# A change to a kernel

A Trainium2 kernel in Tile. Each change is traced through the code before it is run; then its result is given, and at the end why.

## The inputs

From the reference program:

~~~python
D_MODEL = 1024
BATCH = 1
SEQ = 1024
DEPTH = 1
CHUNK = 64
D_POOL = D_MODEL // 2
POOL_WINDOWS = (2, 4, 8, 16)
POOL_GROUPS = len(POOL_WINDOWS)
POOL_GC = D_POOL // POOL_GROUPS
D_MLSTM = D_MODEL // 2
N_HEADS = 4
HEAD_DIM = D_MLSTM // N_HEADS
CONV_K = 4
N_GROUPS = 4
EXPERTS_PER_GROUP = 8
N_EXPERTS = N_GROUPS * EXPERTS_PER_GROUP
TOP_K = 2
D_EXPERT = D_MODEL // 2
MOE_BLOCK = 128
EPS = 1e-6
SPLIT_SIZES = (D_POOL, D_MLSTM, D_MLSTM, D_MLSTM, D_MLSTM, N_HEADS, N_HEADS, D_MODEL, D_MODEL)
N_IN = sum(SPLIT_SIZES)
kernel_name = "hybrid_pool_mlstm_hmoe_block"
_drawn_inputs = setup_inputs
def setup_inputs(seed: int = 0) -> dict:
    key = jax.random.key(seed)
    ks = jax.random.split(key, 24)
    nrm = jax.random.normal
    f32 = jnp.float32
    x = nrm(ks[0], (BATCH, SEQ, D_MODEL), f32)
    g_mix = 1.0 + 0.1 * nrm(ks[1], (DEPTH, D_MODEL), f32)
    w_in = nrm(ks[2], (DEPTH, D_MODEL, N_IN), f32) * D_MODEL ** -0.5
    b_i = 0.1 * nrm(ks[3], (DEPTH, N_HEADS), f32)
    b_f = jnp.linspace(3.0, 6.0, N_HEADS, dtype=f32)[None] + 0.1 * nrm(ks[4], (DEPTH, N_HEADS), f32)
    b_if = jnp.concatenate([b_i, b_f], axis=-1)
    conv_q = nrm(ks[5], (DEPTH, CONV_K, D_MLSTM), f32) * CONV_K ** -0.5
    conv_k = nrm(ks[6], (DEPTH, CONV_K, D_MLSTM), f32) * CONV_K ** -0.5
    g_head = 1.0 + 0.1 * nrm(ks[7], (DEPTH, D_MLSTM), f32)
    w_pool = nrm(ks[8], (DEPTH, POOL_GROUPS, POOL_GC, POOL_GC), f32) * POOL_GC ** -0.5
    pool_scale = 1.0 + 0.1 * nrm(ks[9], (DEPTH, D_POOL), f32)
    w_br_a = nrm(ks[10], (DEPTH, D_POOL, D_MODEL), f32) * D_POOL ** -0.5
    w_br_b = nrm(ks[11], (DEPTH, D_MLSTM, D_MODEL), f32) * D_MLSTM ** -0.5
    w_out = nrm(ks[12], (DEPTH, D_MODEL, D_MODEL), f32) * D_MODEL ** -0.5
    g_ffn = 1.0 + 0.1 * nrm(ks[13], (DEPTH, D_MODEL), f32)
    w_rg = nrm(ks[14], (DEPTH, D_MODEL, N_GROUPS), f32) * D_MODEL ** -0.5
    b_rg = 0.01 * nrm(ks[15], (DEPTH, N_GROUPS), f32)
    w_re = nrm(ks[16], (DEPTH, D_MODEL, N_EXPERTS), f32) * D_MODEL ** -0.5
    b_re = 0.01 * nrm(ks[17], (DEPTH, N_EXPERTS), f32)
    w_e_gate = nrm(ks[18], (DEPTH, N_EXPERTS, D_MODEL, D_EXPERT), f32) * D_MODEL ** -0.5
    w_e_up = nrm(ks[19], (DEPTH, N_EXPERTS, D_MODEL, D_EXPERT), f32) * D_MODEL ** -0.5
    w_e_down = nrm(ks[20], (DEPTH, N_EXPERTS, D_EXPERT, D_MODEL), f32) * D_EXPERT ** -0.5
    g_final = 1.0 + 0.1 * nrm(ks[21], (D_MODEL,), f32)
    return {"x": x, "g_mix": g_mix, "w_in": w_in, "b_if": b_if, "conv_q": conv_q,
            "conv_k": conv_k, "g_head": g_head, "w_pool": w_pool, "pool_scale": pool_scale,
            "w_br_a": w_br_a, "w_br_b": w_br_b, "w_out": w_out, "g_ffn": g_ffn,
            "w_rg": w_rg, "b_rg": b_rg, "w_re": w_re, "b_re": b_re, "w_e_gate": w_e_gate,
            "w_e_up": w_e_up, "w_e_down": w_e_down, "g_final": g_final}
def setup_inputs(seed=0):
    import zlib
    import numpy as np
    out = dict(_drawn_inputs(seed))
    spreads = {}
    factors = {'b_rg': 42.114, 'b_re': 6.237}
    for name, (base, spread) in spreads.items():
        noise = np.random.default_rng([zlib.crc32(name.encode()), seed]).standard_normal(out[name].shape)
        drawn = base * np.exp(spread * noise) if base else spread * noise
        out[name] = __import__('jax').numpy.asarray(drawn.astype(out[name].dtype))
    for name, factor in factors.items():
        out[name] = (out[name] * factor).astype(out[name].dtype)
    return out
~~~

## The kernel

This version passes the check below. Parts that the changes do not touch are left out, as marked.

~~~python
from collections import deque
from contextlib import ExitStack
import concourse.bass as bass
import concourse.tile as tile
from concourse import mybir
from concourse.bass import ds
from concourse.masks import make_identity
from concourse._compat import with_exitstack
F32 = mybir.dt.float32
F32R = mybir.dt.float32r
BF = mybir.dt.bfloat16
I32 = mybir.dt.int32
U32 = mybir.dt.uint32
AF = mybir.ActivationFunctionType
OP = mybir.AluOpType
AX = mybir.AxisListType
P = 128
S = 1024
D = 1024
KT = D // P
TT = S // P
HS = 512
TH = HS // P
DP = 512
H = 4
DH = 128
NE = 32
NG = 4
EG = 8
FE = 512
EPS = 1e-6
BIG = 65536.0
NEG = -1.0e30
C_U, C_Q, C_K, C_V, C_O, C_I, C_F, C_GA, C_GB = 0, 512, 1024, 1536, 2048, 2560, 2564, 2568, 3592
# ... lines 35 to 39 left out
):
    nc = tc.nc
    dbg = dbg or (lambda name, ap: None)
    PSUM = bass.MemoryType.PSUM
    xf = x.rearrange("b s d -> (b s) d")
    of = out.rearrange("b s d -> (b s) d")
# ... lines 46 to 48 left out
    cp = ctx.enter_context(tc.tile_pool(name="cp", bufs=1))
    dram = ctx.enter_context(tc.tile_pool(name="dram", bufs=1, space=bass.MemoryType.DRAM))
    xtd = dram.tile([S, D], F32, name="xtd")
    x1d = dram.tile([HS, D], F32, name="x1d")
    yd = dram.tile([2 * S, D], F32, name="yd")
    def bcast(row, n):
        return bass.AP(tensor=row.tensor, offset=row.offset, ap=[[0, P], [1, n]])
    identf = cp.tile([P, P], F32, name="identf")
    iotaf = cp.tile([P, P], F32, name="iotaf")
    pcol = cp.tile([P, 1], F32, name="pcol")
    onesf = cp.tile([P, NE], F32, name="onesf")
    gates = cp.tile([P, TT, 2], F32, name="gates")
    eids = cp.tile([P, TT, 2], F32, name="eids")
    ranks = cp.tile([P, TT, 2], F32, name="ranks")
    src = cp.tile([P, NE], I32, name="src")
    dst = cp.tile([P, NE], I32, name="dst")
    nov_i = cp.tile([1, 1], I32, name="nov_i")
    dn = ctx.enter_context(ExitStack())
    cd = dn.enter_context(tc.tile_pool(name="cd", bufs=1))
    sm = dn.enter_context(tc.tile_pool(name="sm", bufs=2))
    wp = dn.enter_context(tc.tile_pool(name="wp", bufs=2))
    bxs = ctx.enter_context(ExitStack())
    rp = ctx.enter_context(tc.tile_pool(name="rp", bufs=2, side="right"))
    b8 = ctx.enter_context(tc.tile_pool(name="b8", bufs=4, side="right"))
    bx = bxs.enter_context(tc.tile_pool(name="bx", bufs=6))
    pt = bxs.enter_context(tc.tile_pool(name="pt", bufs=1))
    phs = ctx.enter_context(ExitStack())
    ph = phs.enter_context(tc.tile_pool(name="ph", bufs=1, side="right"))
    pp = dn.enter_context(tc.tile_pool(name="pp", bufs=1, space=PSUM))
    st = {"tk": 0, "every": 4}
    def blk(shape, dt, name):
        return b8.tile(shape, dt, name=name, tag="b8")
    def bl2(shape, dt, name):
        return rp.tile(shape, dt, name=name, tag="b2")
    def blx(shape, dt, name):
        return bx.tile(shape, dt, name=name, tag="bx")
    def t2(shape, dt, name):
        return pt.tile(shape, dt, name=name, tag="t2", bufs=6)
    def t4(t, shape, name, pool=rp, tag="t4"):
        if t % 2 == 0:
            st[tag + name] = pool.tile([P, 2] + shape[1:], F32, name=f"{name}{t}", tag=tag)
        return st[tag + name][:, t % 2]
    def acc(shape, name):
        return pp.tile(shape, F32, name=name, tag="acc", bufs=4)
    def mps(shape, name):
        return pp.tile(shape, F32, name=name, tag="mps", bufs=4)
    xr = [blk([P, 2, D], F32, f"xr{t}") for t in range(2)]
    xr = [xr[t // 2][:, t % 2, :] for t in range(TH)]
    gmixb = cd.tile([P, D], F32, name="gmixb", tag="gb", bufs=2)
    raw0 = [wp.tile([P, 4, 256], F32, name=f"raw0{kh}", tag="raw", bufs=3) for kh in range(2)]
    def vo_src(n, ch, kh):
        c0 = (C_V if n == 0 else C_O) + ch * 256
        return w_in[kh * HS:(kh + 1) * HS, c0:c0 + 256].rearrange("(k p) c -> p k c", p=P)
# ... lines 102 to 108 left out
    epsc = cd.tile([P, 2], F32, name="epsc")
# ... lines 110 to 112 left out
    identb = ph.tile([P, P], BF, name="identb")
    jp = t2([P, P], I32, "jp")
    nc.gpsimd.iota(jp, pattern=[[1, P]], base=0, channel_multiplier=-1)
    maskn = ph.tile([P, P], BF, name="maskn")
    ustrict = cd.tile([P, P], BF, name="ustrict")
    onesb = cd.tile([P, P], BF, name="onesb")
# ... lines 119 to 121 left out
    pcol_i = cd.tile([P, 1], I32, name="pcol_i")
    nc.gpsimd.iota(pcol_i, pattern=[[0, 1]], base=0, channel_multiplier=1)
    gheadb = ph.tile([P, DP], F32, name="gheadb")
    chn = cd.tile([P, 44], F32, name="chn")
    chv = ph.tile([44, P], F32, name="chv")
    bi = ph.tile([H, 2], F32, name="bi")
    wr = cd.tile([P, KT, NG + NE], F32, name="wr")
    brb = cd.tile([P, NG + NE], F32, name="brb")
    def consts():
        nc.gpsimd.tensor_copy(identb, identf)
        nc.gpsimd.tensor_scalar(maskn, jp, 0.0, NEG, op0=OP.is_lt, op1=OP.mult)
        nc.gpsimd.tensor_scalar(ustrict, jp, 0.0, None, op0=OP.is_gt)
        nc.gpsimd.tensor_copy(iotaf, iota_i)
        nc.gpsimd.tensor_copy(pcol, pcol_i)
        nc.gpsimd.memset(onesf, 1.0)
        for g in range(4):
            nc.gpsimd.tensor_scalar(rcnt[:, g, :], iotaf[:, 0:16], 1.0, float(2 ** (g + 1)), op0=OP.add, op1=OP.min)
    def late_consts():
        for n, sr in ((0, conv_q), (1, conv_k)):
            nc.sync.dma_start(chv[16 * n:16 * n + 16], sr[0].rearrange("j (c p) -> (j c) p", p=P))
        nc.sync.dma_start(chv[32:36], pool_scale[0].rearrange("(c p) -> c p", p=P))
        nc.sync.dma_start(chv[36:44], g_ffn[0].rearrange("(c p) -> c p", p=P))
        nc.sync.dma_start(gheadb, bcast(g_head[0], DP))
        tpc = mps([P, 44], "tpc")
        nc.tensor.transpose(tpc, chv, identf[0:44, 0:44])
        nc.vector.tensor_scalar(chn[:, 0:32], tpc[:, 0:32], 0.5, None, op0=OP.mult)
        nc.vector.tensor_copy(chn[:, 32:44], tpc[:, 32:44])
    for n in range(2):
        nc.sync.dma_start(bi[:, n:n + 1], b_if[0, n * H:(n + 1) * H].rearrange("(h o) -> h o", o=1))
    rcnt = ph.tile([P, 4, 16], F32, name="rcnt")
    def late_consts2():
        wpl_r = t2([P, 4, P], F32, "wplr")
        nc.sync.dma_start(wpl_r, w_pool[0].rearrange("g c d -> c g d"))
        split(wpl_h, wpl_l, wpl_r)
        nc.vector.tensor_scalar(gheadb, gheadb, 0.5, None, op0=OP.mult)
        nc.vector.reciprocal(rcnt, rcnt)
    rst = ph.tile([H, P], F32, name="rst")
    nc.vector.memset(rst, 1.0)
    zhist = ph.tile([P, 8, 3], F32, name="zhist")
    nc.gpsimd.memset(zhist, 0.0)
    uhist = ph.tile([P, 4, 16], F32, name="uhist")
    nc.gpsimd.memset(uhist, 0.0)
    mprev = ph.tile([H, 1], F32, name="mprev")
    nc.gpsimd.memset(mprev, 0.0)
    ohr = cd.tile([P, TT, 2, P], BF, name="ohr")
    enc = cd.tile([P, TT, 2, 3, NE], BF, name="enc")
    nc.gpsimd.memset(enc, 0.0)
    tp1 = cd.tile([P, TT], F32, name="tp1")
    for t in range(TT):
        nc.gpsimd.memset(tp1[:, t:t + 1], float((t + 1) * P))
    prevsum = cd.tile([P, NE], BF, name="prevsum")
    nc.gpsimd.memset(prevsum, 0.0)
    def m2(shape, name):
        return ph.tile(shape, F32, name=name, tag="m2", bufs=5)
    def rsqrt(out_ap, v, shape, pool_name, fast=False, explog=False):
        y = sm.tile(shape, F32, name=pool_name + "y", tag="ny" + str(shape[1]))
        a = sm.tile(shape, F32, name=pool_name + "a", tag="na" + str(shape[1]))
        ti = sm.tile(shape, I32, name=pool_name + "i", tag="ni" + str(shape[1]))
# ... lines 180 to 193 left out
    def split(hi, lo, src):
        nc.scalar.activation(hi, src, AF.Copy)
        nc.vector.tensor_tensor(lo, src, hi.bitcast(F32), op=OP.subtract)
    def wpiece(src, shape, name, raw=None):
        if raw is None:
            raw = wp.tile([P] + shape, F32, name=name + "r", tag="raw", bufs=3)
            nc.sync.dma_start(raw, src)
        hi = wp.tile([P] + shape, F32R, name=name + "h", tag="whi", bufs=2)
        lo = wp.tile([P] + shape, F32R, name=name + "l", tag="wlo", bufs=2)
        split(hi, lo, raw)
        return hi, lo
    def wcol(w, c0, nk, name):
        return wpiece(w.rearrange("(k p) c -> p k c", p=P)[:, :, c0:c0 + P], [nk, P], name)
    wpl_h = ph.tile([P, 4, P], F32R, name="wpl_h")
    wpl_l = ph.tile([P, 4, P], F32R, name="wpl_l")
    def mm3(o, ah, al, bh, bl, first, last):
        nc.tensor.matmul(o, ah, bh, start=first, stop=False)
        nc.tensor.matmul(o, ah, bl, start=False, stop=False)
        nc.tensor.matmul(o, al, bh, start=False, stop=last)
    queue = deque()
    def bg(*items):
        queue.extend(items)
    def tick():
        st["tk"] += 1
        if queue and st["tk"] >= st["every"]:
            st["tk"] = 0
            c = queue.popleft()
            c[0](*c[1:])
    def flush():
        while queue:
            c = queue.popleft()
            c[0](*c[1:])
    man = ctx.enter_context(ExitStack())
    man.enter_context(tc.manual_schedule(engines={mybir.EngineType.PE}))
    def p0(hf, t):
        g = hf * TH + t
        if t == 0:
            if hf:
                st["gmix"] = cd.tile([P, D], F32, name="gmixb1", tag="gb", bufs=2)
# ... lines 233 to 239 left out
        else:
            xt = wp.tile([P, D], F32, name=f"x{g}", tag="raw", bufs=3)
            nc.sync.dma_start(xt, xf[g * P:(g + 1) * P])
        xn = t4(t, [P, D], f"xn{hf}")
        ss = sm.tile([P, 1], F32, name=f"ss{g}", tag="ss")
        nc.scalar.activation(xn, xt, AF.Square, accum_out=ss)
        rs = sm.tile([P, 1], F32, name=f"rs{g}", tag="rs")
# ... lines 247 to 249 left out
        else:
            r0_ = sm.tile([P, 1], F32, name=f"r0{g}", tag="ny1")
            a0 = sm.tile([P, 1], F32, name=f"a0{g}", tag="na1")
# ... lines 253 to 257 left out
            eng.scalar_tensor_tensor(rs, a0, 1.5, r0_, op0=OP.add, op1=OP.mult)
        if hf == 0 and t % 2:
            xm = blk([P, D], F32, f"xm{g}")
            nc.gpsimd.tensor_tensor(xm, xt, st["gmix"], op=OP.mult)
# ... lines 262 to 264 left out
        for i in range(2):
# ... lines 266 to 269 left out
            split(st["hh", hf][i][:, :, t * P:(t + 1) * P], st["hl", hf][i][:, :, t * P:(t + 1) * P], tp)
    def zT(hf, o, piece, mid=()):
        wh, wl = piece
        hh, hl = st["hh", hf], st["hl", hf]
        for k in range(KT):
            mm3(o, wh[:, k, :], wl[:, k, :], hh[k // 4][:, k % 4, :], hl[k // 4][:, k % 4, :], k == 0, k == KT - 1)
            tick()
            for km, c in mid:
                if km == k:
                    c[0](*c[1:])
    def u_if(hf):
        raw = ph.tile([P, KT, 8], F32, name=f"ifr{hf}", tag="ifr", bufs=1)
        nc.sync.dma_start(raw, w_in.rearrange("(k p) c -> p k c", p=P)[:, :, C_I:C_I + 8])
        ifh = wp.tile([P, KT, P], F32R, name=f"ifh{hf}", tag="whi", bufs=2)
        ifl = wp.tile([P, KT, P], F32R, name=f"ifl{hf}", tag="wlo", bufs=2)
# ... lines 285 to 305 left out
        rows = ph.tile([P, HS], F32, name=f"rows{hf}", tag="rows")
        if hf == 0:
            nc.gpsimd.memset(rows, 0.0)
        r_s = ph.tile([H, HS], F32, name=f"r_s{hf}", tag="r_s")
# ... lines 310 to 320 left out
    def u_cols(hf):
# ... lines 322 to 325 left out
        acol = ph.tile([P, TH, H], F32, name=f"acol{hf}", tag="acol")
        nc.vector.tensor_copy(acol, ctp[:, :, 0:H])
        ecol = ph.tile([P, TH, 68], F32, name=f"ecol{hf}", tag="ecol")
        nc.scalar.activation(ecol, ctp[:, :, 32:100], AF.Exp)
        wst = ph.tile([P, TH, H], F32, name=f"wst{hf}", tag="wst")
        nc.vector.tensor_scalar(wst, ecol[:, :, 64:68], DH ** -0.5, None, op0=OP.mult)
        wint = ph.tile([P, TH, H], F32, name=f"wint{hf}", tag="wint")
        nc.vector.tensor_copy(wint, ecol[:, :, 0:H])
        st["acol"], st["ecol"], st["wst"], st["wint"] = acol, ecol, wst, wint
    def u_dec(hf):
        decp = mps([P, TH * H], f"decp{hf}")
        nc.tensor.matmul(decp, identf[:, P - 1:P].to_broadcast([P, P]), st["wint"].rearrange("p c h -> p (c h)"),
                         start=True, stop=True)
        dec = ph.tile([P, TH, H], F32, name=f"dec{hf}", tag="dec")
        nc.vector.tensor_copy(dec.rearrange("p c h -> p (c h)"), decp)
        st["dec"] = dec
    def u_qk(hf, n, h):
        if n == 0 and h == 0:
            st["qk"] = [bl2([P, H, HS], F32, f"q{hf}"), bl2([P, H, HS], F32, f"k{hf}")]
        o = acc([P, HS], f"z{hf}{n}{h}")
# ... lines 346 to 352 left out
        def wj(j):
            c = 16 * n + 4 * j + h
            return chn[:, c:c + 1]
# ... lines 356 to 361 left out
    def u_vo(hf, n, ch, lead=False):
# ... lines 363 to 370 left out
        o = [acc([P, 2, 256], f"vo{hf}{n}{ch}{i}") for i in range(2)]
        def part(kh, t, piece):
            wh, wl = piece
            ts = slice(t * P, (t + 1) * P)
            for k in range(4):
                mm3(o[t // 2][:, t % 2, :], hh[kh][:, k, ts], hl[kh][:, k, ts], wh[:, k, :], wl[:, k, :],
                    kh == 0 and k == 0 and t % 2 == 0, kh == 1 and k == 3 and t % 2 == 1)
                if k % 2:
                    tick()
# ... lines 380 to 393 left out
        else:
            for kh in range(2):
                piece = wpiece(vo_src(n, ch, kh), [4, 256], f"wv{hf}{n}{ch}{kh}")
                for t in range(TH):
                    part(kh, t, piece)
        for i in range(2):
            if n == 0:
# ... lines 401 to 409 left out
    def ml_w(hf, c):
        g = hf * TH + c
        cs = slice(c * P, (c + 1) * P)
        wps = mps([P, H, P], f"wps{g}")
        nc.tensor.matmul(wps, identb, maskn[:, None, :].to_broadcast([P, H, P]), start=True, stop=False)
        for h in range(H):
            nc.tensor.matmul(wps[:, h, :], identf[0:H, h:h + 1].to_broadcast([H, P]), st["r"][:, cs],
                             start=False, stop=h == H - 1)
        wgt = m2([P, H, P], f"wgt{g}")
        for h in range(H):
            nc.scalar.activation(wgt[:, h, :], wps[:, h, :], AF.Exp, bias=st["acol"][:, c, h:h + 1])
        st["wgt", c] = wgt
    def ml_s(hf, c):
        g = hf * TH + c
        cs = slice(c * P, (c + 1) * P)
        qT, kT = st["qk"]
        sps = mps([P, H, P], f"sps{g}")
        for h in range(H):
            nc.tensor.matmul(sps[:, h, :], kT[:, h, cs], qT[:, h, cs], start=True, stop=True)
        pm = m2([P, H, P], f"pm{g}")
        nc.vector.scalar_tensor_tensor(pm, sps, DH ** -0.5, st["wgt", c], op0=OP.mult, op1=OP.mult)
        st["pm", c] = pm
    def ml_k(hf, c):
        g = hf * TH + c
        cs = slice(c * P, (c + 1) * P)
        qT, kT = st["qk"]
        ktp = mps([P, H, P], f"ktp{g}")
        for h in range(H):
            nc.tensor.transpose(ktp[:, h, :], kT[:, h, cs], identf)
        kw = m2([P, H, P], f"kw{g}")
        nc.vector.tensor_tensor(kw, ktp, st["wst"][:, c, :][:, :, None].to_broadcast([P, H, P]), op=OP.mult)
        st["kw", c] = kw
    def ml_n(hf, c, h2):
# ... lines 443 to 450 left out
        if g:
            C_prev = st["C", g - 1]
            ep = mps([P, 2, 256], f"ep{g}{h2}")
            for i in range(2):
                h = 2 * h2 + i
                nc.tensor.matmul(ep[:, i, 0:129], qT[:, h, cs], C_prev[:, h, 0:129], start=True, stop=True)
            nc.vector.tensor_tensor(nm[:, hs2, 0:129], ep[:, :, 0:129],
                                    wint[:, c, hs2][:, :, None].to_broadcast([P, 2, 129]), op=OP.mult)
        itp = mps([P, 2, 256], f"itp{g}{h2}")
        for i in range(2):
            h = 2 * h2 + i
            nc.tensor.matmul(itp[:, i, 0:129], pm[:, h, :], v1[:, c, h, 0:129], start=True, stop=True)
        if g:
            nc.vector.tensor_tensor(nm[:, hs2, 0:129], nm[:, hs2, 0:129], itp[:, :, 0:129], op=OP.add)
        else:
            nc.vector.tensor_copy(nm[:, hs2, 0:129], itp[:, :, 0:129])
    def ml_u(hf, c, h2):
# ... lines 468 to 470 left out
        if h2 == 0:
            st["C", g] = ph.tile([P, H, 130], F32, name=f"C{g}", tag="C", bufs=2)
        C_new = st["C", g]
        cps = mps([P, 2, 256], f"cps{g}{h2}")
        for i in range(2):
            h = 2 * h2 + i
            nc.tensor.matmul(cps[:, i, 0:129], kw[:, h, :], v1[:, c, h, 0:129], start=True, stop=True)
        for i in range(2):
            h = 2 * h2 + i
# ... lines 480 to 484 left out
    def ml_h(hf, c):
        g = hf * TH + c
        nm = st["nm", c]
        sb = ph.tile([P, H, 6], F32, name=f"st{g}", tag="st", bufs=2)
        mv = ph.tile([P, H, 2], F32, name=f"mv{g}", tag="mv", bufs=2)
# ... lines 490 to 494 left out
        den = ph.tile([P, H, 1], F32, name=f"den{g}", tag="den", bufs=2)
# ... lines 496 to 498 left out
        vr = ph.tile([P, H], F32, name=f"vr{g}", tag="vr", bufs=2)
# ... lines 500 to 502 left out
        sc = ph.tile([P, H], F32, name=f"sc{g}", tag="sc", bufs=2)
# ... lines 504 to 511 left out
    def ml_c(hf, c):
        g = hf * TH + c
        cs = slice(c * P, (c + 1) * P)
        if c == 0:
            st["hmh"] = blx([P, H, HS], F32R, f"hmh{hf}")
            st["hml"] = blx([P, H, HS], F32R, f"hml{hf}")
        hps = mps([P, H, P], f"hps{g}")
        for h in range(H):
            nc.tensor.transpose(hps[:, h, :], st["hm", c][:, h, :], identf)
        split(st["hmh"][:, :, cs], st["hml"][:, :, cs], hps)
# ... lines 522 to 547 left out
    def u_po(hf, g):
        dh, dl = st["d", g]
        po = acc([P, HS], f"po{hf}{g}")
        mm3(po, wpl_h[:, g, :], wpl_l[:, g, :], dh, dl, True, True)
        psc = chn[:, 32 + g:33 + g]
        plh, pll = st["plh"], st["pll"]
        nc.scalar.activation(plh[:, g, :], po, AF.Copy, scale=psc)
        nc.vector.scalar_tensor_tensor(pll[:, g, :], po, psc, plh[:, g, :].bitcast(F32), op0=OP.mult, op1=OP.subtract)
    def branch(o, piece, j, sh, sl):
        wh, wl = piece
        for k in range(4):
            mm3(o, wh[:, k, j * P:(j + 1) * P], wl[:, k, j * P:(j + 1) * P], sh[:, k, :], sl[:, k, :], k == 0, k == 3)
            tick()
    def brpiece(w, c, name):
        return wpiece(w[:, c * 256:(c + 1) * 256].rearrange("(k p) c -> p k c", p=P), [4, 256], name)
# ... lines 563 to 594 left out
    def perm(ap):
        return ap.rearrange("p (c q k) -> p c k q", c=2, k=4)
    def p4_start(hf):
        st["gffn"] = cd.tile([P, D], F32, name=f"gffnb{hf}", tag="gb", bufs=2)
# ... lines 599 to 605 left out
        if hf:
            st["gffnp"] = cd.tile([P, D], F32, name="gffnp", tag="gb", bufs=2)
            nc.gpsimd.tensor_copy(st["gffnp"].rearrange("p (c k q) -> p c k q", c=2, k=4), perm(st["gffn"]))
            x1p = [r1.tile([P, 2, D], F32, name=f"x1{hf}{i}") for i in range(2)]
# ... lines 610 to 616 left out
        st["ssq"] = sm.tile([P, TH, 2], F32, name=f"ssq{hf}", tag="ssq", bufs=1)
    def finish(hf, t, ch, o):
        g = hf * TH + t
        x1 = st["x1", hf][t]
        xs = x1[:, ch * 512:(ch + 1) * 512]
        nc.vector.scalar_tensor_tensor(xs, o, 0.5, xs, op0=OP.mult, op1=OP.add)
        sq = sm.tile([P, 512], BF, name=f"fsq{g}{ch}", tag="fsq", bufs=1)
        nc.scalar.activation(sq, xs, AF.Square, accum_out=st["ssq"][:, t, ch:ch + 1])
        if ch == 1 and hf == 0:
            nc.sync.dma_start(x1d[g * P:(g + 1) * P], x1)
    def rt_tr(hf, t, k2):
        g = hf * TH + t
        if k2 == 0:
            if not hf:
                st["xT", t] = t4(t, [P, KT, P], f"xqT{hf}")
            elif t == 1:
                st["xT", t] = wp.tile([P, KT, P], F32, name=f"xqT{g}", tag="raw", bufs=3)
            else:
                st["xT", t] = cd.tile([P, KT, P], F32, name=f"xqT{g}", tag="gb", bufs=2)
# ... lines 636 to 639 left out
    def rt_lg(gr, t):
        hf, t0, n = gr
        if t == t0:
            st["lp", t0] = pp.tile([P, n, NG + NE], F32, name=f"lp{hf}{t0}", tag="acc", bufs=4)
        for k in range(KT):
            nc.tensor.matmul(st["lp", t0][:, t - t0, :], st["xT", t][:, k, :], wr[:, k, :], start=k == 0, stop=k == KT - 1)
    def wo_src(ch, kk):
        return w_out[kk * 256:(kk + 1) * 256, ch * 512:(ch + 1) * 512].rearrange("(k p) c -> p k c", p=P)
    def wo_piece(hf, ch, kk, n=0):
        return wpiece(wo_src(ch, kk), [2, 512], f"wo{hf}{ch}{kk}{n}")
    def wo_mm(hf, ch, kk, piece, t, first, last):
        if first:
            st["oo", t] = acc([P, 512], f"wo{hf}{ch}{t}")
        wh, wl = piece
        ts = slice(t * P, (t + 1) * P)
        for k in range(2):
            k8 = 2 * kk + k
            mm3(st["oo", t], st["mgh", k8 // 4][:, k8 % 4, ts], st["mgl", k8 // 4][:, k8 % 4, ts],
                wh[:, k, :], wl[:, k, :], first and k == 0, last and k == 1)
            if hf:
                tick()
        if last:
            finish(hf, t, ch, st["oo", t])
    def b3(ap, shape):
        return ap.to_broadcast(shape)
    def drain(*gens):
        gens = list(gens)
        while gens:
            for g in list(gens):
                if next(g, g) is g:
                    gens.remove(g)
    def rt_rs(gr):
        hf, t0, n = gr
        ssq = st["ssq"]
        rv = sm.tile([P, n], F32, name=f"frv{hf}{t0}", tag=f"frv{hf * t0}", bufs=1)
        nc.vector.tensor_tensor(rv, ssq[:, t0:t0 + n, 0], ssq[:, t0:t0 + n, 1], op=OP.add)
        nc.vector.tensor_scalar(rv, rv, 1.0 / D, EPS, op0=OP.mult, op1=OP.add)
        rs = sm.tile([P, n], F32, name=f"frs{hf}{t0}", tag=f"frs{hf * t0}", bufs=1)
        rsqrt(rs, rv, [P, n], f"fn{hf}{t0}", explog=False)
        for t in range(n):
            st["rs", t0 + t] = rs[:, t:t + 1]
# ... lines 681 to 696 left out
    def half_tile(gr, shape, dt, name):
        hf, t0, n = gr
        if t0 == 0:
            st[name] = sm.tile([P, TH] + shape, dt, name=f"{name}{hf}", tag=name, bufs=1)
        return st[name][:, t0:t0 + n]
# ... lines 702 to 752 left out
    def rt_rank_mm(gr):
        hf, t0, n = gr
        both = st["rt", t0][5]
        rp = mps([P, n, NE], f"rp{hf}{t0}")
        for t in range(n):
            nc.tensor.matmul(rp[:, t, :], onesb, prevsum, start=True, stop=False)
            for t_ in range(t):
                nc.tensor.matmul(rp[:, t, :], onesb, both[:, t_, :], start=False, stop=False)
            nc.tensor.matmul(rp[:, t, :], ustrict, both[:, t, :], start=False, stop=True)
        st["rp", t0] = rp
    def rt_enc(gr, act=False):
        hf, t0, n = gr
        hg = slice(hf * TH + t0, hf * TH + t0 + n)
        eh, both = st["rt", t0][4:]
        if act:
            nc.scalar.activation(enc[:, hg, :, 0, :], eh, AF.Copy, scale=pcol)
            nc.scalar.activation(enc[:, hg, :, 2, :], eh, AF.Copy, scale=float((hf * TH + t0 + 1) * P))
            nc.scalar.activation(enc[:, hg, 1, 1, :], eh[:, :, 1, :], AF.Copy)
            return
        nc.vector.tensor_scalar(enc[:, hg, :, 0, :], eh, pcol, None, op0=OP.mult)
        nc.vector.tensor_tensor(enc[:, hg, :, 2, :], eh, b3(tp1[:, hg, None, None], [P, n, 2, NE]), op=OP.mult)
        nc.vector.tensor_copy(enc[:, hg, 1, 1, :], eh[:, :, 1, :])
    def rt_prev(gr):
        hf, t0, n = gr
        for t in range(n):
            nc.vector.tensor_tensor(prevsum, prevsum, st["rt", t0][5][:, t, :], op=OP.add)
            yield
    def rt_rank(gr):
        hf, t0, n = gr
        hg = slice(hf * TH + t0, hf * TH + t0 + n)
        eh = st["rt", t0][4]
        rj = half_tile(gr, [2, NE], F32, "rj")
        nc.vector.tensor_tensor(rj, eh, b3(st["rp", t0][:, :, None, :], [P, n, 2, NE]), op=OP.mult)
        yield
        nc.vector.reduce_sum(ranks[:, hg, :], rj, axis=AX.X)
        yield
        nc.vector.tensor_tensor(ohr[:, hg], b3(iotaf[:, None, None, :], [P, n, 2, P]), b3(ranks[:, hg, :, None], [P, n, 2, P]),
                                op=OP.is_equal)
    def rt_xq(gr, t, pool=()):
        hf = gr[0]
        g = hf * TH + t
        xq = wp.tile([P, 2, 4, P], F32, name=f"xq{g}", tag="raw", bufs=3) if hf else t4(t, [P, 2, 4, P], f"xq{hf}")
# ... lines 795 to 808 left out
    def rt_gate(hf):
# ... lines 810 to 812 left out
        ng = sm.tile([P, n, 4], F32, name=f"ng{hf}", tag="ng", bufs=1)
        ge = sm.tile([P, n, NG], F32, name=f"ge{hf}", tag="ge", bufs=1)
# ... lines 815 to 828 left out
    RING = (("t4", 2, 0), ("b2", 1, 0), ("r0", 3, 1), ("b2", 1, 0), ("r1", 6, 1), ("b8", 4, 2))
    ring = [(tag, pool) for tag, n, pool in RING for _ in range(n)]
    RA = len(ring)
    raws = {}
    order = []
    for e in range(NE + 1):
        if e < NE:
            order += [(e, c) for c in range(4)]
        if e:
            order += [(e - 1, 4), (e - 1, 5)]
    where = {ec: n for n, ec in enumerate(order)}
    def rawslot(n, shape, name):
        tag, pool = ring[n % RA]
        pool = rp if pool == 0 else b8 if pool == 2 else r0 if tag == "r0" else r1
        return pool.tile(shape, F32, name=name, tag=tag, bufs=2 if pool is rp else dict((a, b) for a, b, _ in RING)[tag])
    def load(n, q=nc.sync):
        e, c = order[n]
        if c < 4:
            w = w_gate if c < 2 else w_up
            srcap = w[e, (c % 2) * 512:(c % 2) * 512 + 512, :].rearrange("(p k) f -> p k f", k=4)
            raws[n] = raws.get(n) or rawslot(n, [P, 4, FE], f"rw{n}")
        else:
            srcap = w_down[e, (c - 4) * 256:(c - 4) * 256 + 256, :].rearrange("(p k) f -> p k f", k=2)
            raws[n] = raws.get(n) or rawslot(n, [P, 4, FE], f"rw{n}")
        dst_ = raws[n] if c < 4 else raws[n].rearrange("p a b -> p (a b)").rearrange("p (a b) -> p a b", a=2)
        q.dma_start(dst_, srcap)
    def run(*calls):
        for c in calls:
            c[0](*c[1:])
    for hf in range(2):
# ... lines 859 to 863 left out
        if hf == 0:
            u_vo(0, 0, 0, True)
            consts()
            run(vo[1])
# ... lines 868 to 874 left out
            def rank0():
                rt_rank_mm(gr)
                rt_enc(gr)
                drain(rt_rank(gr))
                drain(rt_prev(gr))
# ... lines 880 to 894 left out
        bg(ml[1][0], *mn[0], *ml[1][1:])
        run(vo[2], vo[3])
        bg((ml_h, hf, 0), ml[2][0], *mn[1], *ml[2][1:])
        bg((ml_c, hf, 0), (ml_h, hf, 1), ml[3][0], *mn[2], *ml[3][1:])
        bg((ml_c, hf, 1), (ml_h, hf, 2), *mn[3])
        bg((ml_c, hf, 2), (ml_h, hf, 3), (ml_c, hf, 3))
        run(*[(u_u, hf, g) for g in (3, 2, 1, 0)])
        for c in range(KT):
            u_ga(hf, c)
        for c in range(KT):
            u_gb(hf, c)
            if hf:
                if c == 0:
                    phs.close()
                    r0 = ctx.enter_context(tc.tile_pool(name="r0", bufs=1, side="right", reuse_waits="tile"))
                    load(0)
                    load(1)
                elif c <= 3:
                    load(c + 2)
                elif c == 5:
                    load(2)
        if hf:
            bxs.close()
            r1 = ctx.enter_context(tc.tile_pool(name="r1", bufs=1, side="right", reuse_waits="tile"))
        p4_start(hf)
        for ch in range(2):
            pcs = []
            for kk in range(4):
                pcs.append(wo_piece(hf, ch, kk))
                for t in range(TH - hf * ch):
                    wo_mm(hf, ch, kk, pcs[kk], t, kk == 0, kk == 3)
                if hf == 0 and kk % 2 == 0:
                    p0(1, 2 * ch + kk // 2)
                if hf and 4 * ch + kk < 7:
                    load(6 + 4 * ch + kk, nc.scalar)
    ga_, gc_, gb_ = (1, 0, 2), (1, 2, 1), (1, 3, 1)
    t = TH - 1
    wo_mm(1, 1, 2, pcs[2], t, True, False)
    wo_mm(1, 1, 3, pcs[3], t, False, False)
    rt_rs((1, 0, 3))
    pcs[0] = wo_piece(1, 1, 0, 1)
    pcs[1] = wo_piece(1, 1, 1, 1)
    load(13)
    load(14)
    st["f1"] = sm.tile([P, 6], F32, name="f1", tag="f1", bufs=1)
    st["ssq0"] = st["f1"][:, 0:1]
    nc.vector.tensor_scalar(st["ssq0"], st["ssq"][:, t, 0:1], D * EPS, None, op0=OP.add)
    vman = ExitStack()
    vman.enter_context(tc.manual_schedule(engines={mybir.EngineType.DVE, mybir.EngineType.SP}))
    run((rt_tr, 1, 0, 0), (rt_tr, 1, 0, 1), (rt_tr, 1, 1, 0), (rt_tr, 1, 1, 1), (rt_lg, ga_, 0))
    st["every"], st["tk"] = 1, 0
    bg((run, (rt_lg, ga_, 1), (rt_tr, 1, 2, 0)), (rt_tr, 1, 2, 1))
    wo_mm(1, 1, 0, pcs[0], t, False, False)
    rt_xq(ga_, 0, (0, 1))
    load(15)
    rt_xq(ga_, 1, (0, 1))
    load(16)
    rt_xq(gc_, 2, (0, 1))
    drain(rt_top(ga_))
    wo_mm(1, 1, 1, pcs[1], t, False, True)
    rt_lg(gc_, 2)
    rt_rank_mm(ga_)
    run((rt_tr, 1, t, 0), (rt_tr, 1, t, 1), (rt_lg, gb_, t))
    rt_enc(ga_)
    def rs_xq():
        yield from rt_rs1(t)
        yield
        rt_xq(gb_, t, (1,))
    drain(rs_xq(), rt_top(gc_), rt_prev(ga_))
    rt_rank_mm(gc_)
    rt_enc(gc_, True)
    def after():
        yield from rt_prev(gc_)
        yield from rt_rank(ga_)
        yield from rt_rank(gc_)
    drain(rt_top(gb_), after())
    both = st["rt", t][5]
    dbg("eids", eids)
    dbg("ranks", ranks)
    def decode(idp, n, src, dst, pool, name):
        f = pool.tile([P, n], F32, name=name + "f", tag="idf", bufs=1)
        nc.vector.tensor_scalar(f, idp[:, 0, :], 0.0, BIG, op0=OP.is_equal, op1=OP.mult)
        nc.vector.scalar_tensor_tensor(src, idp[:, 0, :], -float(P), f, op0=OP.add, op1=OP.add)
        nc.vector.scalar_tensor_tensor(dst, idp[:, 1, :], float(S), src, op0=OP.mult, op1=OP.add)
    rt_rank_mm(gb_)
    rt_enc(gb_, True)
    drain(rt_rank(gb_))
    cnp = mps([P, NE], "cnp")
    idp = mps([P, 2, NE], "idp")
    for n in range(2 * TT):
        e_ = enc[:, n // 2, n % 2]
        nc.tensor.matmul(idp.rearrange("p a e -> p (a e)"), ohr[:, n // 2, n % 2, :], e_[:, 0:2, :].rearrange("p a e -> p (a e)"),
                         start=n == 0, stop=False)
        nc.tensor.matmul(idp[:, 0, :], ohr[:, n // 2, n % 2, :], e_[:, 2, :], start=False, stop=n == 2 * TT - 1)
    nc.tensor.matmul(cnp, onesb, prevsum, start=True, stop=False)
    nc.tensor.matmul(cnp, onesb, both[:, 0, :], start=False, stop=True)
    decode(idp, NE, src, dst, sm, "id")
    nbi = cp.tile([P, NE], I32, name="nbi")
    nbf = cp.tile([P, NE], F32, name="nbf")
    cum = cp.tile([P, NE], F32, name="cum")
    nc.vector.tensor_scalar(nbi, cnp, float(P - 1), None, op0=OP.add)
    nc.vector.tensor_single_scalar(nbi, nbi, 7, op=OP.arith_shift_right)
    nc.vector.tensor_scalar(nbf, nbi, -1.0, 0.0, op0=OP.add, op1=OP.max)
    nc.vector.tensor_tensor_scan(cum, onesf, nbf, 0.0, op0=OP.mult, op1=OP.add)
    nc.vector.tensor_copy(nov_i, cum[0:1, NE - 1:NE])
    rt_gate(1)
    vman.close()
    dn.close()
    mo = ctx.enter_context(ExitStack())
    mp = mo.enter_context(tc.tile_pool(name="mp", bufs=1, reuse_waits="tile"))
    mq = mo.enter_context(tc.tile_pool(name="mq", bufs=1, space=PSUM, reuse_waits="tile"))
    PAD = (41792 - 41088) // 4
    early = {}
    def mt(shape, dt, name, tag, bufs):
        if early.get(tag):
            return early[tag].pop(0)
        return mp.tile(shape, dt, name=name, tag=tag, bufs=bufs)
    ov = {}
    for tag, shape, dt, bufs in (("ys", [D], F32, 2), ("xl", [2, FE], F32, 1), ("xh", [KT, P], F32, 1), ("hp", [2, 2, P], F32, 1),
                                 ("hh", [4, P], F32, 1), ("hl", [4, P], F32R, 1), ("pad", [PAD], F32, 1), ("whi2", [1024], F32R, 1),
                                 ("whi1", [1024], F32R, 1), ("whi0", [1024], F32R, 1), ("xg", [D], F32, 2), ("wlo", [1024], F32R, 2)):
        ts = [mp.tile([P] + shape, dt, name=f"{tag}_{n}", tag=tag, bufs=bufs) for n in range(bufs)]
        if tag == "xg":
            xgs = ts
        elif tag in ("wlo", "whi0", "whi1", "whi2", "hl", "ys"):
            early[tag] = ts
        else:
            ov[tag] = ts[0]
    ov["ys"] = list(early["ys"])
    nc.gpsimd.memset(xgs[0], 0.0)
    def gather(e):
        nc.gpsimd.indirect_dma_start(out=xgs[e % 2], out_offset=None, in_=xtd,
                                     in_offset=bass.IndirectOffsetOnAxis(ap=src[:, e:e + 1], axis=0),
                                     bounds_check=S - 1, oob_is_err=False)
    def xtrans(e):
        xg = xgs[e % 2]
        xh = mt([P, KT, P], F32R, f"xh{e}", "xh", 1)
        xl = mt([P, KT, P], F32R, f"xl{e}", "xl", 1)
        for k2 in range(2):
            tp = mq.tile([P, 4, P], F32, name=f"tp{e}{k2}", tag="tr", bufs=2)
            for k in range(4):
                nc.tensor.transpose(tp[:, k, :], xg[:, (4 * k2 + k) * P:(4 * k2 + k + 1) * P], identf)
            split(xh[:, 4 * k2:4 * k2 + 4, :], xl[:, 4 * k2:4 * k2 + 4, :], tp)
        st["x", e] = (xh, xl)
    def piece(ec, half):
        if (ec, half) in pre:
            return pre.pop((ec, half))
        n = where[ec]
        if half == 0 and n + RA < 6 * NE:
            load(n + RA)
        rw = raws[n]
        hi = mt([P, 1024], F32R, f"wh{n}{half}", f"whi{(2 * n + half) % 3}", 1)
        lo = mt([P, 1024], F32R, f"wl{n}{half}", "wlo", 2)
        sl = rw.rearrange("p k f -> p (k f)")[:, half * 1024:(half + 1) * 1024]
        split(hi, lo, sl)
        return hi, lo
    def gate_up(e, n, mid=None):
        xh, xl = st["x", e]
        o = mq.tile([P, FE], F32, name=f"gu{e}{n}", tag="gu", bufs=4)
        for c in range(2):
            for half in range(2):
                wh, wl = piece((e, 2 * n + c), half)
                for k in range(2):
                    kk = 4 * c + 2 * half + k
                    fs = slice(k * FE, (k + 1) * FE)
                    mm3(o, xh[:, kk, :], xl[:, kk, :], wh[:, fs], wl[:, fs], kk == 0, kk == KT - 1)
                if mid and c == 0 and half == 1:
                    mid[0](*mid[1:])
        return o
    def glu(e, og, ou):
        hp = mt([P, 2, 2, P], F32, f"hp{e}", "hp", 1)
        nc.scalar.activation(hp, og.rearrange("p (c q k) -> p c k q", c=2, k=2), AF.Silu)
        nc.vector.tensor_tensor(hp, hp, ou.rearrange("p (c q k) -> p c k q", c=2, k=2), op=OP.mult)
        st["hp", e] = hp
    def htrans(e):
        hp = st["hp", e]
        tp = mq.tile([P, 4, P], F32, name=f"th{e}", tag="tr", bufs=2)
        for k in range(4):
            nc.tensor.transpose(tp[:, k, :], hp[:, k // 2, k % 2, :], identf)
        hh = mt([P, 4, P], F32R, f"hh{e}", "hh", 1)
        hl = mt([P, 4, P], F32R, f"hl{e}", "hl", 1)
        split(hh, hl, tp)
        st["h", e] = (hh, hl)
    scat = []
    def down(e):
        hh, hl = st["h", e]
        yo = [mq.tile([P, 512], F32, name=f"y{e}{n}", tag="yo", bufs=2) for n in range(2)]
        for c in range(2):
            for k in range(2):
                kk = 2 * c + k
                wh, wl = piece((e, 4 + c), k)
                for n in range(2):
                    ns = slice(n * 512, (n + 1) * 512)
                    mm3(yo[n], hh[:, kk, :], hl[:, kk, :], wh[:, ns], wl[:, ns], kk == 0, kk == 3)
        ys = mt([P, D], F32, f"ys{e}", "ys", 2)
        for n in range(2):
            nc.scalar.activation(ys[:, n * 512:(n + 1) * 512], yo[n], AF.Copy)
        return ys
    def scatter(e, ys):
        sc = nc.gpsimd.indirect_dma_start(out=yd, out_offset=bass.IndirectOffsetOnAxis(ap=dst[:, e:e + 1], axis=0),
                                          in_=ys, in_offset=None, bounds_check=2 * S - 1, oob_is_err=False)
        for o_ in scat:
            tc.declare_no_dep(sc.ins, o_.ins, reason="rows of other slots")
        scat.append(sc)
        return sc
    spm = ctx.enter_context(ExitStack())
    spm.enter_context(tc.manual_schedule(engines={mybir.EngineType.SP}))
    gather(0)
    pre = {}
    nov = nc.values_load(nov_i[0:1, 0:1], min_val=0, max_val=16)
    spm.close()
    man.close()
    with tc.For_i(0, nov, 1) as it:
        le = mp.tile([P, NE], F32, name="ole", tag="ole")
        nc.vector.tensor_scalar(le, cum, iotaf[:, ds(it, 1)], None, op0=OP.is_le)
        ebs = mp.tile([P, 2], F32, name="ebs", tag="ebs")
        nc.vector.reduce_sum(ebs[:, 0:1], le, axis=AX.X)
        oe_i = mp.tile([1, 1], I32, name="oe_i", tag="oe_i")
        nc.vector.tensor_scalar(oe_i, ebs[0:1, 0:1], float(NE - 1), None, op0=OP.min)
        nc.vector.tensor_tensor(le, le, cum, op=OP.mult)
        nc.vector.reduce_max(ebs[:, 1:2], le, axis=AX.X)
        nc.vector.tensor_tensor(ebs[:, 1:2], iotaf[:, ds(it, 1)], ebs[:, 1:2], op=OP.subtract)
        nc.vector.tensor_scalar(ebs[:, 1:2], ebs[:, 1:2], 1.0, float(P), op0=OP.add, op1=OP.mult)
        em = mp.tile([P, TT, 2], F32, name="em", tag="em")
        nc.vector.tensor_scalar(em, eids, ebs[:, 0:1], None, op0=OP.is_equal)
        rk = mp.tile([P, TT, 2], F32, name="rk", tag="rk")
        nc.vector.tensor_scalar(rk, ranks, ebs[:, 1:2], None, op0=OP.subtract)
        oidp = mq.tile([P, 2, 1], F32, name="oidp", tag="tr", bufs=2)
        for n in range(2 * TT):
            oh = mp.tile([P, P], BF, name="oh", tag="oh", bufs=2)
            nc.vector.tensor_scalar(oh, iotaf, rk[:, n // 2, n % 2:n % 2 + 1], None, op0=OP.is_equal)
            en = mp.tile([P, 3], BF, name="en", tag="en", bufs=2)
            emn = em[:, n // 2, n % 2:n % 2 + 1]
            nc.vector.tensor_tensor(en[:, 0:1], emn, pcol, op=OP.mult)
            nc.vector.tensor_scalar(en[:, 1:2], emn, float(n % 2), None, op0=OP.mult)
            nc.vector.tensor_scalar(en[:, 2:3], emn, float((n // 2 + 1) * P), None, op0=OP.mult)
            nc.tensor.matmul(oidp.rearrange("p a e -> p (a e)"), oh, en[:, 0:2], start=n == 0, stop=False)
            nc.tensor.matmul(oidp[:, 0, :], oh, en[:, 2:3], start=False, stop=n == 2 * TT - 1)
        osrc = mp.tile([P, 1], I32, name="osrc", tag="osrc")
        odst = mp.tile([P, 1], I32, name="odst", tag="odst")
        decode(oidp, 1, osrc, odst, mp, "oid")
        xg = xgs[1]
        nc.vector.memset(xg, 0.0)
        nc.gpsimd.indirect_dma_start(out=xg, out_offset=None, in_=xtd,
                                     in_offset=bass.IndirectOffsetOnAxis(ap=osrc[:, 0:1], axis=0),
                                     bounds_check=S - 1, oob_is_err=False)
        xT = ov["xh"]
        for k2 in range(2):
            tp = mq.tile([P, 4, P], F32, name="otp", tag="tr", bufs=2)
            for k in range(4):
                nc.tensor.transpose(tp[:, k, :], xg[:, (4 * k2 + k) * P:(4 * k2 + k + 1) * P], identf)
            nc.vector.tensor_copy(xT[:, 4 * k2:4 * k2 + 4, :], tp)
        er = nc.sync.value_load(oe_i[0:1, 0:1], min_val=0, max_val=NE - 1)
        wts = [ov["xl"], ov["ys"][1].rearrange("p (k f) -> p k f", k=2)]
        ps = []
        nw = 0
        for n, w in ((0, w_gate), (1, w_up)):
            o = mq.tile([P, FE], F32, name=f"ogu{n}", tag="gu", bufs=4)
            for c in range(2):
                for half in range(2):
                    wt = wts[nw % len(wts)]
                    nw += 1
                    nc.sync.dma_start(wt, w[ds(er, 1), c * 512:(c + 1) * 512, :].rearrange(
                        "o (p k) f -> p (o k) f", k=4)[:, 2 * half:2 * half + 2, :])
                    for k in range(2):
                        kk = 4 * c + 2 * half + k
                        nc.tensor.matmul(o, xT[:, kk, :], wt[:, k, :], start=kk == 0, stop=kk == KT - 1)
            ps.append(o)
        hp = ov["hp"]
        nc.scalar.activation(hp, ps[0].rearrange("p (c q k) -> p c k q", c=2, k=2), AF.Silu)
        nc.vector.tensor_tensor(hp, hp, ps[1].rearrange("p (c q k) -> p c k q", c=2, k=2), op=OP.mult)
        tp = mq.tile([P, 4, P], F32, name="otp", tag="tr", bufs=2)
        for k in range(4):
            nc.tensor.transpose(tp[:, k, :], hp[:, k // 2, k % 2, :], identf)
        hT = ov["hh"]
        nc.vector.tensor_copy(hT, tp)
        yo = [mq.tile([P, 512], F32, name=f"oy{n}", tag="yo", bufs=2) for n in range(2)]
        for c in range(2):
            for k in range(2):
                wt = wts[nw % len(wts)]
                nw += 1
                nc.sync.dma_start(wt.rearrange("p k f -> p (k f)"), w_down[ds(er, 1), c * 256:(c + 1) * 256, :].rearrange(
                    "o (p k) f -> p (o k) f", k=2)[:, k, :])
                for n in range(2):
                    nc.tensor.matmul(yo[n], hT[:, 2 * c + k, :], wt[:, n, :], start=c == 0 and k == 0,
                                     stop=c == 1 and k == 1)
        ys = ov["ys"][0]
        for n in range(2):
            nc.vector.tensor_copy(ys[:, n * 512:(n + 1) * 512], yo[n])
        nc.gpsimd.indirect_dma_start(out=yd, out_offset=bass.IndirectOffsetOnAxis(ap=odst[:, 0:1], axis=0),
                                     in_=ys, in_offset=None, bounds_check=2 * S - 1, oob_is_err=False)
    man = ctx.enter_context(ExitStack())
    man.enter_context(tc.manual_schedule(engines={mybir.EngineType.PE}))
    nc.gpsimd.memset(xgs[1], 0.0)
    gather(1)
    for n_ in range(3):
        pre[((0, n_ // 2), n_ % 2)] = piece((0, n_ // 2), n_ % 2)
    xtrans(0)
    def y_lo(t):
        return nc.sync.dma_start(zs[t], yd[2 * t * P:(2 * t + 2) * P].rearrange("(a p) d -> p a d", p=P))
    def z_lo(t):
        for a in range(2):
            nc.vector.scalar_tensor_tensor(zs[t][:, a, :], zs[t][:, a, :], gates[:, 2 * t + a, 0:1], x1s[t][:, a, :],
                                           op0=OP.mult, op1=OP.add)
    for e in range(NE + 1):
        if e < NE:
            og = gate_up(e, 0, (htrans, e - 1) if e else None)
            glu(e, og, gate_up(e, 1))
            if e + 2 < NE:
                gather(e + 2)
            if e + 1 < NE:
                xtrans(e + 1)
        else:
            htrans(e - 1)
        if e == NE:
            zs = [rawslot(6 * NE + t, [P, 2, D], f"z{t}") for t in range(TH)]
            yhi = [rawslot(6 * NE + 4 + t, [P, 2, D], f"yh{t}") for t in range(TH)]
            rawslot(6 * NE + 8, [P, 2, D], "spare")
            gfb = rawslot(6 * NE + 9, [P, D], "gfb")
            nc.sync.dma_start(gfb, bcast(g_final, D))
            x1s = []
            for t in range(2):
                x1s.append(rawslot(6 * NE + 10 + t, [P, 2, D], f"x1r{t}"))
                nc.sync.dma_start(x1s[t], x1d[2 * t * P:(2 * t + 2) * P].rearrange("(a p) d -> p a d", p=P))
            x1s += st["x1p", 1]
            lo_reads = [y_lo(t) for t in range(TH)]
        if e:
            ys = down(e - 1)
            sc = scatter(e - 1, ys)
    for r_ in lo_reads:
        tc.declare_no_dep(sc.ins, r_.ins, reason="the last expert is no token's lower one")
    man.close()
    sm = ctx.enter_context(tc.tile_pool(name="smf", bufs=1))
    warm = sm.tile([P, 1], F32, name="warm")
    nc.scalar.activation(warm, ys[:, 0:1], AF.Square)
    nc.scalar.activation(warm, warm, AF.Sqrt)
    def y_hi(t):
        nc.sync.dma_start(yhi[t], yd[S + 2 * t * P:S + (2 * t + 2) * P].rearrange("(a p) d -> p a d", p=P))
    ss = sm.tile([P, TT], F32, name="oss")
    rs = sm.tile([P, TT], F32, name="ors")
    na = sm.tile([P, TT], F32, name="ona")
    def fin_m(t, a):
        g = 2 * t + a
        xa, yj = zs[t][:, a, :], yhi[t][:, a, :]
        nc.vector.scalar_tensor_tensor(xa, yj, gates[:, g, 1:2], xa, op0=OP.mult, op1=OP.add)
        nc.scalar.activation(yj, xa, AF.Square, accum_out=ss[:, g:g + 1])
    def fin_s(t):
        gs = slice(2 * t, 2 * t + 2)
        nc.vector.tensor_scalar(ss[:, gs], ss[:, gs], 1.0 / D, EPS, op0=OP.mult, op1=OP.add)
        nc.scalar.activation(rs[:, gs], ss[:, gs], AF.Sqrt)
    def fin_r(t):
        gs = slice(2 * t, 2 * t + 2)
        r, n, v = rs[:, gs], na[:, gs], ss[:, gs]
        nc.vector.reciprocal(r, r)
        nc.vector.tensor_tensor(n, r, r, op=OP.mult)
        nc.vector.scalar_tensor_tensor(n, n, -0.5, v, op0=OP.mult, op1=OP.mult)
        nc.vector.scalar_tensor_tensor(r, n, 1.5, r, op0=OP.add, op1=OP.mult)
    def fin_o(t, a, pool):
        g = 2 * t + a
        xa, yj, r = zs[t][:, a, :], yhi[t][:, a, :], rs[:, g:g + 1]
        if pool:
            nc.scalar.activation(yj, xa, AF.Copy, scale=r)
            nc.gpsimd.tensor_tensor(yj, yj, gfb, op=OP.mult)
        else:
            nc.vector.scalar_tensor_tensor(yj, xa, r, gfb, op0=OP.mult, op1=OP.mult)
    def fin_d(t, a):
        g = 2 * t + a
        nc.sync.dma_start(of[g * P:(g + 1) * P], yhi[t][:, a, :])
    fs = ctx.enter_context(ExitStack())
    fs.enter_context(tc.manual_schedule(engines={mybir.EngineType.DVE, mybir.EngineType.Activation}))
    for t in range(TH):
        y_hi(t)
    for t in range(TH):
        z_lo(t)
    run((fin_m, 0, 0), (fin_m, 0, 1), (fin_m, 1, 0), (fin_s, 0), (fin_m, 1, 1), (fin_r, 0), (fin_o, 0, 1, True), (fin_o, 0, 0, False),
        (fin_s, 1), (fin_m, 2, 0), (fin_r, 1), (fin_o, 1, 1, True), (fin_o, 1, 0, False), (fin_m, 2, 1),
        (fin_s, 2), (fin_m, 3, 0), (fin_r, 2), (fin_o, 2, 1, True), (fin_m, 3, 1), (fin_o, 2, 0, False), (fin_s, 3), (fin_r, 3),
        (fin_o, 3, 0, False), (fin_o, 3, 1, False))
    for t in range(TH):
        for a in range(2):
            fin_d(t, a)
_INS = ['x', 'g_mix', 'w_in', 'b_if', 'conv_q', 'conv_k', 'g_head', 'w_pool', 'pool_scale', 'w_br_a', 'w_br_b',
        'w_out', 'g_ffn', 'w_rg', 'b_rg', 'w_re', 'b_re', 'w_e_gate', 'w_e_up', 'w_e_down', 'g_final']
_OUTS = [((1, 1024, 1024), 'float32')]
def kernel(**inputs):
    import numpy as _np
    import concourse.bacc as _bacc
    import concourse.tile as _tile
    from concourse import mybir as _mybir
    from concourse.bass_utils import run_bass_kernel_spmd as _run
    nc = _bacc.Bacc("TRN2", target_bir_lowering=False, num_devices=1)
    arrays, args = {}, []
    for name in _INS:
        a = _np.ascontiguousarray(inputs[name])
        arrays[f"in_{name}_dram"] = a
        args.append(nc.dram_tensor(f"in_{name}_dram", a.shape, _mybir.dt.from_np(a.dtype), kind="ExternalInput").ap())
    for i, (shape, dtype) in enumerate(_OUTS):
        dt = _mybir.dt.from_np(_np.dtype(dtype))
        args.append(nc.dram_tensor(f"out_{i}_dram", shape, dt, kind="ExternalOutput").ap())
    with _tile.TileContext(nc) as tc:
        kernel_body(tc, *args)
    r = _run(nc, [arrays], core_ids=[0])
    return r.results[0]["out_0_dram"]
~~~

## The check

Each version is built for the chip and then run in the instruction-level simulator with its race detector on. The run must end, and the outputs must be finite and agree with the reference within bounds. A version can fail by a data race, a semaphore race, a deadlock, NaN or inf, wrong values, a read of memory that it has not written, or a refusal by the build. The simulator fills memory that was never written with NaN and refuses most reads of bytes that still belong to an earlier tile. Tile gives a tile its slot at its first write; tiles of one tag take their slots in the order in which the code first writes them, while other ready work may be reordered; a deadlock over slots is found when the kernel is built.

## Change 1, to the kernel above

~~~diff
--- before.py
+++ after.py
@@ -1098,9 +1098,11 @@
         scat.append(sc)
         return sc
     spm = ctx.enter_context(ExitStack())
-    spm.enter_context(tc.manual_schedule(engines={mybir.EngineType.SP}))
+    spm.enter_context(tc.manual_schedule(engines={mybir.EngineType.SP, mybir.EngineType.Pool}))
     gather(0)
     pre = {}
+    for n_ in range(3):
+        pre[((0, n_ // 2), n_ % 2)] = piece((0, n_ // 2), n_ % 2)
     nov = nc.values_load(nov_i[0:1, 0:1], min_val=0, max_val=16)
     spm.close()
     man.close()
@@ -1187,8 +1189,6 @@
     man.enter_context(tc.manual_schedule(engines={mybir.EngineType.PE}))
     nc.gpsimd.memset(xgs[1], 0.0)
     gather(1)
-    for n_ in range(3):
-        pre[((0, n_ // 2), n_ % 2)] = piece((0, n_ // 2), n_ % 2)
     xtrans(0)
     def y_lo(t):
         return nc.sync.dma_start(zs[t], yd[2 * t * P:(2 * t + 2) * P].rearrange("(a p) d -> p a d", p=P))
~~~

### Trace

1. The diff, in order.
 - Hunk 1a: `manual_schedule` around `gather(0)` and `values_load` now names SP and Pool, so both keep code order.
 - Hunk 1b: the three-trip `piece` loop moves to just before `nov = nc.values_load(...)`, hence before `tc.For_i(0, nov, 1)`. It touches tags `whi0..2`, `wlo`, raws 0 and 1, and two ring `load` calls.
 - Hunk 2: the old copy, after the For_i and after `gather(1)`, is removed.

2. Names. `pre = {}` stands before the moved loop, and `piece` tests `(ec, half) in pre`, so the lookup is legal. `raws[0]` and `raws[1]` were loaded by `load(0)` and `load(1)` inside the `u_gb` loop of hf=1. `early` was filled by the `ov` loop. Every name has a value, and the bytes read are those of the right weights.

3. Trips by hand. `order` starts (0,0),(0,1),(0,2),(0,3), so `where[(0,0)]`=0 and `where[(0,1)]`=1.
 - n_=0: piece((0,0),0), n=0, hi tag whi(0%3)=whi0, lo wlo.
 - n_=1: piece((0,0),1), n=0, hi whi1, lo wlo.
 - n_=2: piece((0,1),0), n=1, hi whi2, lo wlo.
 The three hi tiles come from `early`, one each, and have no earlier holder.

4. The lo tiles. `early["wlo"]` holds two tiles, `wlo_0` and `wlo_1`; trips 0 and 1 pop them. On trip 2 the list is empty, so `mp.tile(..., tag="wlo", bufs=2)` makes a third tile of a two-slot tag. When is the first slot free? `wlo_0` sits in `pre[((0,0),0)]`, and its reader is the second matmul of `mm3` in `gate_up(0, 0)`, which is written after the For_i. The release depends on all accessors, so the DVE subtract of trip 2 needs a post-loop PE matmul to finish.

5. Can that subtract slide past the loop? In the old place nothing but ready work separated it from `gate_up`, and DVE was free to reorder there, so it could wait for the matmul. Now it is traced ahead of a dynamic loop whose body uses DVE, PE, ACT, SP and Pool and whose back edge is an all-engine barrier. Work written before the loop belongs before it, and `gate_up(0, 0)` belongs after it. The slot wait therefore points across the loop in the wrong direction. This rests on the loop being a boundary for scheduling; step 6 checks whether a second chain gives the same result.

6. The loads inside `piece`. `if half == 0 and n + RA < 6 * NE: load(n + RA)`, with RA = 2+1+3+1+6+4 = 17.
 - Trip 0 calls `load(17)`: ring[0] is t4, two slots held by raws 0 and 1. It needs raw 0 released. Raw 0's readers are the splits of trips 0 and 1, both before the loop, on ACT and DVE, which are not under manual order there (`vman.close()` came earlier). SP simply waits for them; this load closes.
 - Trip 2 calls `load(18)`: ring[1] is t4, and it needs raw 1 released. Raw 1's readers are the split of (0,1) half 0 in trip 2 and the split of (0,1) half 1. That last one is not in `pre`; it is made by `piece((e, 2 * n + c), half)` in `gate_up(0, 0)` with c=1, after the loop.
 `load(18)` goes on `nc.sync`, and SP is under `manual_schedule` until `spm.close()`. Its DMA therefore precedes SP's part of `values_load` and the loop's `er = nc.sync.value_load(...)`. SP cannot reach the loop until raw 1 is released; raw 1 is released only by ACT and DVE work after the loop, and the loop needs SP. The cycle closes without relying on step 5.

7. Could the loop be skipped when `nov` is 0? The bound itself comes from `values_load`, behind `load(18)` on SP, and slots are assigned at build time, so a zero count does not help.

8. Remaining places. Pool in manual order: `gather(0)` reads `src`, written by `decode` on DVE earlier, and `memset(xgs[0])` precedes it. Nothing there waits on post-loop work, so Pool adds no cycle. Of the SBUF tiles made before it, the loop writes `xh`, `xl`, `ys`, `hp`, `hh`, `xgs[1]`; none is `whi*` or `wlo`, so the pre-made pieces would not be overwritten by it. After hunk 2, `xtrans(0)` still follows the loop and `gather(0)`. No new operand is illegal: `split` is the same ACT copy and DVE subtract in SBUF.

9. Weighing. Two slot waits cross the For_i backwards: the third `wlo` tile against `gate_up(0, 0)`'s first matmuls, and `load(18)` against the split of raw 1's second half. Both hold on every schedule that respects code order of the first writes of a tag. No data fault can come earlier, since the scheduler meets the cycle while the kernel is built. The forecast is a slot deadlock reported by the build.

Verdict before the run: it deadlocks (chance of passing: 3 in 100).

### Result

The version deadlocked.

~~~text
DeadlockException: Deadlock detected!
Tile rw20_6592 (needed by I-6593, InstDMACopy from kernel.py::854) is waiting for a slot of tag 'r0' of pool 'r0' (bufs=3); all of that tag's slots are held by rw3_5273, rw4_5332, rw5_5385.
Tile rw19_6570 (needed by I-6571, InstDMACopy from kernel.py::854) is waiting for a slot of tag 'b2' of pool 'rp' (bufs=2); all of that tag's slots are held by rw2_5497, rw6_5657.
Tile rw24_6712 (needed by I-6713, InstDMACopy from kernel.py::854) is waiting for a slot of tag 'r1' of pool 'r1' (bufs=6); all of that tag's slots are held by rw10_5794, rw11_5820, rw12_5846, rw7_5689, rw8_5721, rw9_5765.
Tile rw30_6884 (needed by I-6885, InstDMACopy from kernel.py::854) is waiting for a slot of tag 'b8' of pool 'b8' (bufs=4); all of that tag's slots are held by rw13_5924, rw14_5926, rw15_5998, rw16_6004.
Tile wh11_6559 (needed by I-6561, InstActivation from kernel.py::195) is waiting for a slot of tag 'whi0' of pool 'mp' (bufs=1); all of that tag's slots are held by whi0_0_6241.
Tile wh20_6572 (needed by I-6574, InstActivation from kernel.py::195) is waiting for a slot of tag 'whi1' of pool 'mp' (bufs=1); all of that tag's slots are held by whi1_0_6240.
Tile wh21_6582 (needed by I-6584, InstActivation from kernel.py::195) is waiting for a slot of tag 'whi2' of pool 'mp' (bufs=1); all of that tag's slots are held by whi2_0_6239.
Tile wl10_6260 (needed by I-6262, InstTensorTensor from kernel.py::196) is waiting for a slot of tag 'wlo' of pool 'mp' (bufs=2); all of that tag's slots are held by wlo_0_6244, wlo_1_6245.
Tile rw18_6258 (needed by I-6259, InstDMACopy from kernel.py::854) is waiting for a slot of tag 't4' of pool 'rp' (bufs=2); all of that tag's slots are held by rw17_6252, rw1_5220.
If the tiles on a line above must be live at the same time, raise bufs= for their tag or give some of them another tag.
  line 1294, in kernel: with _tile.TileContext(nc) as tc:
~~~

## Trying a fix

Steps 4 and 6 found both chains: `wl10_6260` waits for `wlo` behind `wlo_0_6244` and `wlo_1_6245`, and `rw18_6258` waits for `t4` beside `rw17_6252` behind `rw1_5220`. Both waits start in trip 2, so only that trip must return after the loop.

~~~diff
--- before.py
+++ after.py
@@ -1102,5 +1102,5 @@
     gather(0)
     pre = {}
-    for n_ in range(3):
+    for n_ in range(2):
         pre[((0, n_ // 2), n_ % 2)] = piece((0, n_ // 2), n_ % 2)
     nov = nc.values_load(nov_i[0:1, 0:1], min_val=0, max_val=16)
@@ -1190,4 +1190,5 @@
     nc.gpsimd.memset(xgs[1], 0.0)
     gather(1)
+    pre[((0, 1), 0)] = piece((0, 1), 0)
     xtrans(0)
     def y_lo(t):
~~~

Two trips take exactly the two early `wlo` tiles, and `load(17)` waits only for the two splits of raw 0, both written before the loop. `load(18)` and the third low tile come after it, as in the passing kernel. No tag gains space. The remaining risk is the manual order of Pool and SP, or bytes under `whi0`, `whi1` and `wlo` that an earlier tile still holds; nothing printed shows such a reader beyond the loop. Chance of passing: 88 in 100.

The patched version passed the check.

The pass bears out that with trip 2 behind the loop neither slot wait closes a cycle across it; the patched version was not run on a chip. It cures the fault. The third piece and `load(18)` lose their place ahead of the loop. "only that trip must return after the loop" is too strong: a third `wlo` slot with `load(18)` alone held back would break both waits too, though no run tested its space. The Pool order passed, but was not tested alone.

## Why change 1 failed

The deciding rule, from the slot allocation in the code and the message: work that the loop has to wait for must not need a slot that only work held behind the loop frees. Which of the two waits struck first is not shown; of the message's other lines, `wh11_6559` is raw 1's second split, and the rest are later tiles queued behind.

Before the change the same three trips stood after the loop, with the matmuls and splits that free their slots free to follow.

On a chip. The build stops while the instructions are being ordered, so no program exists and nothing reaches a chip.

The trace in hindsight. Steps 4 and 6 decided it, and the message bears out both waits.

Step 6 says the cycle "closes without relying on step 5" but does not show what keeps raw 1's second split after the loop. The code does: that split waits for `whi0`, held for `gate_up(0, 0)`, whose matmuls read the `xh` tile of `xtrans(0)`; tag `xh` has one slot, and `ov["xh"]` is written first, in the loop. Step 6 also blames only the half 1 split, "That last one"; trip 2's own subtract, stuck for `wlo`, holds raw 1 too.

Step 5 rested on an assumption about the loop as boundary; the deadlock does not settle it, since the chain through `load(18)` closes without it.

To carry over. When weight pieces are prefetched ahead of a dynamic loop, count the pieces against the `bufs` of every tag they use, and find, for each slot and each ring load they trigger, whether the reader that frees it is written before or after the loop.
